# A change to a kernel

A Trainium2 kernel in raw Bass. Each change is traced through the code before it is run; then its result is given, and at the end why.

## The inputs

From the reference program:

~~~python
D_MODEL = 1024
BATCH = 1
SEQ = 1024
DEPTH = 1
D_MIX = D_MODEL
C_CONV = D_MIX // 4
C_POOL = D_MIX // 4
C_ATTN = D_MIX - C_CONV - C_POOL
DIFF_HEADS = 4
DIFF_HEAD_DIM = C_ATTN // (2 * DIFF_HEADS)
CONV_WIDTH = 31
POOL_WINDOWS = (2, 4, 8, 16)
POOL_GROUP = C_POOL // len(POOL_WINDOWS)
N_IN = 2 * C_CONV + C_POOL + 3 * C_ATTN
N_EXPERT_GROUPS = 4
EXPERTS_PER_GROUP = 4
N_EXPERTS = N_EXPERT_GROUPS * EXPERTS_PER_GROUP
D_EXPERT = D_MODEL // 4
MOE_TOP_K = 2
ATTN_BLOCK = 128
NORM_EPS = 1e-6
DEPTH_2 = 2
PLE_DIM = 256
EPS = 1e-6
MLA_HEADS = 4
MLA_Q_RANK = 384
MLA_KV_RANK = 256
MLA_NOPE = 128
MLA_ROPE = 64
MLA_V = 128
MLA_WIDTH = MLA_HEADS * MLA_V
ROPE_THETA = 10000.0
Q_BLOCK = 128
GLA_HEADS = 4
GLA_DK = 64
GLA_DV = 128
GLA_WIDTH = GLA_HEADS * GLA_DV
GLA_GATE_RANK = 16
GLA_TAU = 16.0
GLA_CHUNK = 64
D_MIX_2 = MLA_WIDTH + GLA_WIDTH
D_IN = sum(IN_SPLITS)
_drawn_inputs = setup_inputs
def setup_inputs(seed=0):
    out = dict(first_inputs(seed))
    for name, value in second_inputs(seed + 1).items():
        if name != "x":
            out[name + "_2"] = value
    return out
def setup_inputs(seed=0):
    import zlib
    import numpy as np
    out = dict(_drawn_inputs(seed))
    spreads = {}
    factors = {'conv_b': 3.333,
     'conv_ln_g': 4.686,
     'conv_ln_b': 5.549,
     'conv_pw_b': 3.004,
     'pool_scale': 4.021,
     'q_norm_g': 4.034,
     'k_norm_g': 3.552,
     'attn_sub_norm_g': 2.822,
     'router_g_b': 7.978,
     'router_e_b': 8.0,
     'ln_mix_2': 3.304,
     'mla_q_norm_2': 8.0,
     'mla_kv_norm_2': 8.0,
     'gla_b_gate_fwd_2': 4.463,
     'gla_b_gate_bwd_2': 4.271,
     'gla_out_norm_2': 6.697,
     'ple_norm_2': 8.0,
     'final_norm_2': 2.791}
    for name, (base, spread) in spreads.items():
        noise = np.random.default_rng([zlib.crc32(name.encode()), seed]).standard_normal(out[name].shape)
        drawn = base * np.exp(spread * noise) if base else spread * noise
        out[name] = __import__('jax').numpy.asarray(drawn.astype(out[name].dtype))
    for name, factor in factors.items():
        out[name] = (out[name] * factor).astype(out[name].dtype)
    return out
~~~

## The kernel

This version passes the check below. Parts that the changes do not touch are left out, as marked.

~~~python
from contextlib import ExitStack
import numpy as np
import concourse.bass as bass
from concourse import mybir
F32 = mybir.dt.float32
F32R = mybir.dt.float32r
I32 = mybir.dt.int32
U32 = mybir.dt.uint32
ALU = mybir.AluOpType
ACT = mybir.ActivationFunctionType
AX = mybir.AxisListType
ds = bass.ds
P = 128
S = 1024
D = 1024
NT = S // P
KD = D // P
HALF = 512
EPS = 1e-6
TAPS = 31
# ... lines 21 to 25 left out
PADP = 16
# ... lines 27 to 37 left out
V_AG, V_FG, V_CB, V_LG, V_LB, V_PB, V_PS, V_QG, V_KG, V_SG, V_FR, V_CW = 0, 8, 16, 18, 20, 22, 24, 26, 27, 28, 29, 37
NV1 = V_CW + 2 * TAPS
L_MIX, L_PLE, L_QN, L_KVN, L_GB, L_GO = 0, 8, 16, 19, 21, 25
# ... lines 41 to 60 left out
    def link(self, ins):
        self.n += 1
        ins.then_inc(self.semaphore, 1)
        self.eng.wait_ge(self.semaphore, self.base + self.n)
def settle(eng, semaphore):
    eng.sem_inc(semaphore, 1)
def accumulate(pe, o, pairs):
    last = len(pairs) - 1
    for i, (l, r) in enumerate(pairs):
        mm = pe.matmul(o, l, r, start=(i == 0), stop=(i == last))
    return mm
def accumulate_split(pe, o, parts, before=None):
    last = len(parts) - 1
    for i, (lh, ll, rh, rl) in enumerate(parts):
# ... lines 75 to 78 left out
        mm = pe.matmul(o, ll, rh, start=False, stop=(i == last))
    return mm
def program(nc, A, out):
    ctx = ExitStack()
    with ctx:
# ... lines 84 to 92 left out
        MIX = sb("MIX", [P, KD, S])
# ... lines 94 to 96 left out
        xn = sb("xn", [P, 2, D])
# ... lines 98 to 128 left out
        ident = sb("ident", [P, P])
        ones = sb("ones", [P, P])
        vec1 = sb("vec1", [P, NV1])
# ... lines 132 to 134 left out
        eps = sb("eps", [P, 1])
# ... lines 136 to 139 left out
        rope_w = sb("rope", [P, S + PADP])
# ... lines 141 to 147 left out
        pwb = small[:, 256:512].rearrange("p (c n) -> p c n", c=2)
        marks = sb("marks", [P, 48])
        ps = ctx.enter_context(nc.psum_tensor("ps", [P, 8, HALF], F32))
        psf = ps[:, :, :].rearrange("p b n -> p (b n)")
        def bank(b, n=HALF, at=0):
            return ps[:, b, at:at + n]
# ... lines 154 to 161 left out
        MXf = MIX[:, :, :].rearrange("p k t -> p (k t)")
# ... lines 163 to 165 left out
            return flat[:, i * S:(i + n) * S]
        u_pad = Hf[:, 0:2108].rearrange("p (c t) -> p c t", c=2)
        y_cv = Hf[:, 2108:4156].rearrange("p (c t) -> p c t", c=2)
        sq_cv = Hf[:, 0:2048].rearrange("p (c t) -> p c t", c=2)
        sig_g = Hf[:, 2108:4156].rearrange("p (c t) -> p c t", c=2)
        p_pad = Hf[:, 4156:6236].rearrange("p (c t) -> p c t", c=2)
# ... lines 172 to 178 stand in the diff
        qn = X[:, 9216:10240].rearrange("p (b n) -> p b n", b=2)
        V1 = WFf.rearrange("p (t n) -> p t n", t=NT)
        sS = [[slot(HTf, i) for i in range(3)], [slot(HTf, i) for i in (3, 4)]]
        ATb = slot(HTf, 5, 2).rearrange("p (b k q) -> p b k q", b=2, k=8)
# ... lines 183 to 188 stand in the diff
        TURNS = [sum(b // 4 + 1 for _, b in BLOCKS[:g]) for g in range(NB + 1)]
        qsum = stat[:, 0:16].rearrange("p (b g) -> p b g", b=2)
        qrs = stat[:, 16:32].rearrange("p (b g) -> p b g", b=2)
        lam4 = stat[:, 32:40]
        sm = sb("sm", [P, 4, 16])
        cpw = xn[:, 0, 512:1024].rearrange("p (k n) -> p k n", k=2)
# ... lines 195 to 233 left out
        wd = MXf[:, 0:4096].rearrange("p (b k n) -> p b k n", b=2, k=2)
# ... lines 235 to 237 left out
        in_row = slot(MXf, 6, 2).rearrange("p (c n) -> p c n", c=16)
# ... lines 239 to 241 left out
        hg = MXf[:, 4096:6144].rearrange("p (b n) -> p b n", b=2)
        hg_step = MXf[:, 4096:6144].rearrange("p (b n k) -> p b k n", b=2, k=KD)
# ... lines 244 to 253 left out
        hgT = MXf[:, 6144:8192].rearrange("p (b k n) -> p b k n", b=2, k=KD)
# ... lines 255 to 262 left out
        ks, Asum, Af, Ab = (MIX[:, i, :] for i in range(4))
# ... lines 264 to 273 left out
        sq_kv = [xn[:, 1, :], slot(X, 8)]
# ... lines 275 to 280 left out
        p_tok = [a.rearrange("p (t c) -> p t c", t=NT) for a in (slot(X, 3, 2), slot(MXf, 0, 2))]
        wpp = [a.rearrange("p (c n) -> p c n", c=2) for a in (slot(X, 5, 2), slot(MXf, 2, 2))]
# ... lines 283 to 290 left out
        kr0 = xn[64:P, 1, :]
# ... lines 292 to 319 left out
        b_w, b_ready, b_evac = sems("b_w", 3), sem("b_ready"), sems("b_evac", 2)
# ... lines 321 to 323 left out
        cv_dve, pool_d = sem("cv_dve"), sem("pool_d")
        pl_ready, pl_evac = sem("pl_ready"), sem("pl_evac")
        ln_pe, ln_dve, ln_act = sem("ln_pe"), sem("ln_dve"), sem("ln_act")
        pw_ready, pw_evac = sem("pw_ready"), sem("pw_evac")
        lam_e, padded = sem("lam_e"), sem("padded")
        pw_in = sem("pw_in")
        s_ready, s_max, s_neg, e_ready, a_ready, t_ready, at_evac, o_ready, o_cp, o_n, ot_ready, ot_evac = (
# ... lines 331 to 380 left out
        def nt_act(act, N, t, ready, stored=None, squares=None, scale=True):
            if t < NT:
# ... lines 383 to 387 left out
                act.activation(xn[:, t % 2, :] if squares is None else squares, H[:, t, :], ACT.Square, accum_out=ss[:, t:t + 1]).then_inc(n_ss, 1)
            if t >= 1 and scale:
# ... lines 390 to 393 left out
                act.activation(xn[:, (t - 1) % 2, :], H[:, t - 1, :], ACT.Copy, scale=rs[:, t - 1:t]).then_inc(n_xn, 1)
# ... lines 395 to 416 left out
        def part_hi(act, to, of):
            act.activation(to, of, ACT.Copy).then_inc(wh_ready, 1)
# ... lines 419 to 436 left out
        def ht_hi(act, t):
            act.wait_ge(n_ht, ht_ready(0, t + 1))
            ts = slice(t * P, (t + 1) * P)
            act.activation(HTr[:, :, ts], MIX[:, :, ts], ACT.Copy).then_inc(mx_hi, 1)
        def ht_lo(dve, t):
            dve.wait_ge(mx_hi, t + 1)
            ts = slice(t * P, (t + 1) * P)
            dve.tensor_tensor(MIXr[:, :, ts], MIX[:, :, ts], HTr[:, :, ts].bitcast(F32), ALU.subtract).then_inc(mx_lo, 1)
# ... lines 445 to 456 left out
        def mix1_hi(act, t):
            ts = slice(t * P, (t + 1) * P)
            act.activation(HTr[:, :, ts], MIX[:, :, ts], ACT.Copy).then_inc(mx_hi, 1)
        def mix1_lo(dve, t):
            dve.wait_ge(mx_hi, NT + t + 1)
            ts = slice(t * P, (t + 1) * P)
            dve.tensor_tensor(MIXr[:, :, ts], MIX[:, :, ts], HTr[:, :, ts].bitcast(F32), ALU.subtract).then_inc(mx_lo, 1)
# ... lines 464 to 480 left out
        def proj_piece(pe, r, i):
# ... lines 482 to 486 left out
            accumulate(pe, bank(proj_banks[r] + i % 2), [(pT[r][:, c, t * P:(t + 1) * P], wpp[r][:, c, n * HALF:(n + 1) * HALF]) for c in range(2)]).then_inc(pg_ready, 1)
        def proj_evac(act, r, i):
            t, n = i // 2, i % 2
            act.wait_ge(pg_ready, r * 2 * NT + i + 1)
            act.activation(proj[r][:, t, n * HALF:(n + 1) * HALF], bank(proj_banks[r] + i % 2), ACT.Copy).then_inc(pg_sg, 1)
# ... lines 492 to 521 left out
        def _(sp):
# ... lines 523 to 530 left out
            for u in range(6):
                c, kind = u // 3, u % 3
                if u == 3:
                    with nc.allow_non_contiguous_dma(reason="gains and biases, one value a partition"):
# ... lines 535 to 546 left out
                        sp.wait_ge(padded, 1)
                        for g in range(4):
                            r = slice(64 * (g % 2), 64 * (g % 2) + 64)
                            sp.dma_start(pwb[r, g // 2, r], A["pool_w"][0, g]).then_inc(pw_in, 16)
# ... lines 551 to 556 left out
            for b in range(3):
# ... lines 558 to 561 left out
                if b == 1:
                    sp.wait_ge(b_ready, 2)
                    sp.dma_start(cpw, A["conv_pw_w"][0].rearrange("(k p) n -> p k n", p=P)).then_inc(pw_in, 16)
# ... lines 565 to 567 left out
            sp.wait_ge(pw_ready, 4)
            sp.wait_ge(pl_ready, 4)
            for t in range(NT):
                sp.dma_start(H[:, t, :], A["x"][0, t * P:(t + 1) * P, :]).then_inc(x_in[t], 16)
            sp.wait_ge(o_ready, HEADS * NT)
# ... lines 573 to 587 left out
            with sp.Fori(0, NT // 2) as i:
                for p in range(2):
                    sp.wait_ge(n_xn, i * 2 + (NT + p + 1))
                    sp.dma_start(xn_dram[ds((i * 2 + p) * P, P), :], xn[:, p, :]).then_inc(xn_st[p], 16)
# ... lines 592 to 698 left out
        def _(pool):
# ... lines 700 to 703 left out
            pool.memset(ones[:, :], 1.0).then_inc(idready, 1)
            pool.memset(mhalf[:, :], -0.5)
            pool.memset(eps[:, :], EPS).then_inc(idready, 1)
            pool.memset(vec2[:, LAYERS, :], 0.0)
            pool.memset(pwb[:, :, :], 0.0).then_inc(padded, 1)
# ... lines 709 to 720 left out
            for c in range(2):
# ... lines 722 to 729 left out
                for lo, ww in ((0, wA), (64, wB)):
# ... lines 731 to 735 left out
                    last = pool.tensor_tensor(pp[r, 2 * PADP:W0], ww[r, 2 * PADP:W0], pp[r, 2 * PADP:W0], ALU.subtract)
                    chain.link(last)
            pool.sem_inc(pool_d, 1)
            for q in range(NB):
                o, ssq, rsq = on[:, q % 3, :], sm[:, q % 4, 8:9], sm[:, q % 4, 9:10]
                pool.wait_ge(o_cp, q + 1)
# ... lines 742 to 752 left out
            pool.wait_ge(o_ready, HEADS * NT)
# ... lines 754 to 804 left out
            def layer(L):
# ... lines 806 to 820 left out
                pool.memset(MIX[:, 2:4, :], 0.0).then_inc(z_ready, 1)
# ... lines 822 to 862 left out
        def _(act):
            with nc.allow_non_contiguous_dma(reason="a gain, one value a partition"):
                act.dma_start(vec1[:, V_AG:V_AG + 8], A["attn_norm_g"][0].rearrange("(c p) -> p c", p=P)).then_inc(ag_in, 16)
            for t in range(NT):
                nt_act(act, 0, t, lambda t: (x_in[t], 16), squares=psf[:, 6 * HALF:8 * HALF], scale=False)
# ... lines 868 to 882 left out
            act.wait_ge(padded, 3)
            for c in range(2):
                for half in range(2):
                    n = 6 * c + half
                    act.wait_ge(b_ready, n + 1)
                    act.activation(sig_g[:, c, half * HALF:(half + 1) * HALF], bank(n % 2), ACT.Sigmoid).then_inc(b_evac[n % 2], 1)
# ... lines 889 to 892 left out
                for half in range(2):
                    n = 6 * c + 4 + half
                    act.wait_ge(b_ready, n + 1)
                    act.activation(p_pad[:, c, PADP + half * HALF:PADP + (half + 1) * HALF], bank(n % 2), ACT.Copy).then_inc(b_evac[n % 2], 1)
# ... lines 897 to 900 left out
            act.activation(lam4[:, 2:4], lam4[:, 0:2], ACT.Exp).then_inc(lam_e, 1)
            for n in range(3 * NT):
                act.wait_ge(c_ready, n + 1)
                if n < 2 * NT:
# ... lines 905 to 907 left out
                    act.activation(qtok[:, n % 2, :], bank(n % 2), ACT.Copy)
                    act.activation(xn[:, n % 2, 0:HALF], bank(n % 2), ACT.Square).then_inc(c_evac, 1)
                else:
                    act.activation(V1[:, n - 2 * NT, :], bank(n % 2), ACT.Copy).then_inc(c_evac, 1)
                if n < NT:
                    c_hi(act, 1, n)
# ... lines 914 to 943 stand in the diff
                    for j in range(b // 4 + 1):
                        act.wait_ge(t_ready, TURNS[q] + j + 1)
                        if q >= 2:
                            act.wait_ge(o_ready, q - 1)
                        k = min(4, b + 1 - 4 * j)
                        act.activation(ATb[:, q % 2, 4 * j:4 * j + k, :], quads(4 + j)[:, 0:k, :], ACT.Copy).then_inc(at_evac, 1)
                if g < NB:
                    W = (BLOCKS[g][1] + 1) * P
                    for m in range(2):
                        act.wait_ge(s_neg, 2 * g + m + 1)
                        w = sS[m][g % (3 - m)][:, 0:W]
                        act.activation(w, w, ACT.Exp, bias=sm[:, g % 4, 2 + m:3 + m], accum_out=sm[:, g % 4, 4 + m:5 + m]).then_inc(e_ready, 1)
                if g >= 3:
                    q = g - 3
                    act.wait_ge(o_ready, q + 1)
                    if q >= 3:
                        act.wait_ge(ot_ready, q - 2)
                    act.activation(on[:, q % 3, :], bank(6, P, (q % 4) * P), ACT.Copy, scale=sm[:, q % 4, 6:7])
                    if q >= 1:
                        act.wait_ge(o_cp, q)
                    act.activation(osq, bank(6, P, (q % 4) * P), ACT.Square, scale=sm[:, q % 4, 6:7], accum_out=sm[:, q % 4, 8:9]).then_inc(o_cp, 1)
                if NB - NT <= g < NB:
                    o_hi(act, 0, g - (NB - NT))
            act.wait_ge(ot_evac, NB)
            for t in range(3):
                mix1_hi(act, t)
            for t in range(NT):
                if t + 3 < NT:
                    mix1_hi(act, t + 3)
# ... lines 973 to 975 left out
            for half in range(2):
                act.wait_ge(rt_ready, half + 1)
                act.activation(lgT[:, half * HALF:(half + 1) * HALF], bank(half), ACT.Copy).then_inc(rt_cp, 1)
            proj_turn_evac(act, 1, 0)
            act.wait_ge(rx, 1)
            act.activation(ge, ge, ACT.Exp).then_inc(rx, 1)
            proj_turn_evac(act, 1, 1)
            act.wait_ge(rx, 3)
            act.activation(le, le, ACT.Exp).then_inc(rx, 1)
# ... lines 985 to 988 left out
            def gate_up_hi(i, o):
                p = o % 2
                act.wait_ge(m_wgu[p], i * 32 + (32 * (o // 2) + 32))
                for g in range(2):
                    act.activation(wgu_hi[:, g, :, :], wgu[:, p, g, K0:KD, :], ACT.Copy).then_inc(m_gh, 1)
            def rows_hi_of(i, o):
                act.wait_ge(m_ht, i * 2 + (o + 1))
                act.activation(hgT_hi[:, :, :], hgT[:, o % 2, K0:KD, :], ACT.Copy).then_inc(m_xh, 1)
            def down_hi(i, o):
                p = o % 2
                act.wait_ge(m_wd[p], i * 16 + (16 * (o // 2) + 16))
                for k in range(2):
                    act.activation(wd_hi[:, k, :], wd[:, p, k, :], ACT.Copy).then_inc(m_dh, 1)
            def expert_act(i, o):
                t = i * 2 + o
                if has(i, o - 1):
                    act.wait_ge(m_at, t)
                    wait_past(act, m_dn, i * 2 + (o - 1))
                    act.activation(act_hi[:, :, :], quads(4)[:, 0:2, :], ACT.Copy).then_inc(m_aT, 1)
# ... lines 1008 to 1014 left out
                if has(i, o - 1):
# ... lines 1016 to 1018 left out
                    act.activation(yb[:, p, :], psf[:, 6 * HALF:8 * HALF], ACT.Copy).then_inc(m_y, 1)
# ... lines 1020 to 1030 left out
            def rows_hi(act, L, t):
                act.wait_ge(n_ht, ht_ready(L * 2 + 2, t + 1))
                ts = slice(t * P, (t + 1) * P)
                act.activation(HTr[:, :, ts], MIX[:, :, ts], ACT.Copy).then_inc(mx_hi, 1)
# ... lines 1035 to 1038 left out
            def layer(L):
                hc = Chain(act, act_chain, L * PER)
                def unit_hi(u):
                    w, n = 1 - u % 2, UNITS[u][3]
                    act.wait_ge(u_w[u % 2], L * 16 * W_LAYER[u % 2] + 16 * W_SOFAR[u])
                    act.activation(wu_hi[:, w, :, 0:n], WF[:, w, :, 0:n], ACT.Copy).then_inc(uh_ready, 1)
# ... lines 1045 to 1051 left out
                def evac(kind, i, between=None):
                    u = UI[(kind, i)]
                    for half in range(2):
                        hs = slice(half * HALF, (half + 1) * HALF)
                        act.wait_ge(u_ready, L * 2 * NU + 2 * u + half + 1)
                        if kind == "kl":
                            for to, at, m in ((0, 0, 64), (64, 32, 32), (96, 0, 32)):
                                act.activation(krr[to:to + m, hs], ps[at:at + m, half, :], ACT.Copy)
                            act.wait_ge(lz_ready, L * 2 + 1)
                            act.activation(lr_rows[64:P, hs], ps[64:P, half, :], ACT.Copy).then_inc(lr_hi, 1)
                        if kind in ("gq", "gk"):
                            if i == 1:
                                act.wait_ge(*gla(L, "q", 1))
                            dup, scale = (q_dup, 64 ** -0.5) if kind == "gq" else (k_dup, 1.0)
                            for h in range(2):
                                for r in range(2):
                                    o = act.activation(dup[h][64 * r:64 * r + 64, hs], ps[64 * h:64 * h + 64, half, :], ACT.Copy, scale=scale)
                        if kind == "gv":
                            o = act.activation(gv[i % 2][:, hs], bank(half), ACT.Copy)
# ... lines 1071 to 1074 left out
                        if kind in ("cq", "ckv"):
# ... lines 1076 to 1079 left out
                            if (kind, i) == ("ckv", 1):
                                act.wait_ge(*gla(L, "done", 3))
                            to, sq = (c_q, sq_q) if kind == "cq" else (c_kv, sq_kv)
# ... lines 1083 to 1090 left out
                    if kind == "gv":
                        for half in range(2):
                            act.wait_ge(v_tp, L * 8 + (2 * i + half + 1))
                            act.activation(gv[i % 2][:, half * HALF:(half + 1) * HALF], bank(half), ACT.Copy).then_inc(v_ev, 1)
                def gate(h):
# ... lines 1096 to 1098 left out
                    for half in range(2):
                        hs, bias = slice(half * HALF, (half + 1) * HALF), vl[:, L_GB + h:L_GB + h + 1]
# ... lines 1101 to 1104 left out
                    act.activation(gt, gt, ACT.Ln, bias=ones[:, 0:1]).then_inc(g_act, 1)
                def exps(h):
# ... lines 1107 to 1110 left out
                    act.activation(gt, gt, ACT.Exp, scale=-1 / 16.0).then_inc(g_act, 1)
                    act.wait_ge(*gla(L, "d", h))
                    act.activation(la, la, ACT.Exp, scale=1 / 16.0).then_inc(g_act, 1)
# ... lines 1114 to 1116 left out
                    act.activation(decay, lasts, ACT.Exp, scale=1 / 16.0).then_inc(g_act, 1)
# ... lines 1118 to 1124 left out
                def square(h):
                    act.wait_ge(*gla(L, "o", h))
                    if h >= 1:
                        act.wait_ge(*gla(L, "done", h - 1))
# ... lines 1129 to 1131 left out
                def inv_rms(to, b, width, done):
# ... lines 1133 to 1135 left out
                    act.activation(to, to, ACT.Exp, scale=-0.5).then_inc(done, 1)
# ... lines 1137 to 1158 left out
                def latent_hi(i):
                    act.wait_ge(l_c, L * 2 + 1)
                    act.activation(cq_hi[:, i, :], c_q[i], ACT.Copy).then_inc(cqh_ready, 1)
                def up_hi(h):
                    act.wait_ge(uw[h % 2], L * 128 + 64 * (h // 2) + 64)
                    act.activation(uq_hi[h % 2][:, :, :], uq[h % 2], ACT.Copy).then_inc(uqh_ready, 1)
# ... lines 1165 to 1170 left out
                act.activation(kr_hi, kr, ACT.Copy).then_inc(z_ready, 1)
                assert hc.n == PER, hc.n
                def fill(f):
# ... lines 1174 to 1178 left out
                    act.activation(to, bank(f % 2), ACT.Copy).then_inc(fh_ready, 1)
                def weights_hi(i, k):
# ... lines 1181 to 1183 left out
                    act.activation(w_hi[n][:, k, :], WT[:, n, k, :], ACT.Copy).then_inc(wh_ready, 1)
                def mix_hi(t):
                    ts = slice(t * P, (t + 1) * P)
                    act.activation(HTr[:, :, ts], MIX[:, :, ts], ACT.Copy).then_inc(mx_hi, 1)
# ... lines 1188 to 1193 left out
                for g in range(STEPS):
                    if g < 4 * NT:
# ... lines 1196 to 1198 left out
                        act.activation(xn[:, g % 2, :], psf[:, (2 + 2 * (g % 2)) * HALF:(4 + 2 * (g % 2)) * HALF], ACT.Exp, scale=MLA_SCALE,
                                       bias=sm[:, g % 2, 1:2], accum_out=sm[:, g % 2, 2:3]).then_inc(a_e, 1)
# ... lines 1201 to 1205 left out
                    if 1 <= g <= 4 * NT:
# ... lines 1207 to 1210 left out
                        for i in range(2):
                            act.wait_ge(a_t[i], L * 4 * NT + q + 1)
                            act.activation(PTr[G % 2][:, 0, 4 * i:4 * i + 4, (q % 2) * P:(q % 2 + 1) * P], quads(6 + i), ACT.Copy).then_inc(pt_hi, 1)
# ... lines 1214 to 1256 left out
        def _(pe):
# ... lines 1258 to 1272 left out
            for u in range(6):
                pe.wait_ge(wl_ready, u + 1)
                for half in range(2):
                    n, hs = 2 * u + half, slice(half * HALF, (half + 1) * HALF)
                    if n >= 2:
                        pe.wait_ge(b_evac[n % 2], n // 2)
# ... lines 1279 to 1282 left out
            pe.wait_ge(b_evac[0], 6)
            pe.wait_ge(b_evac[1], 6)
            def turn(n):
# ... lines 1286 to 1288 left out
                for h in range(4):
                    tp = pe.transpose(bank(2 + n % 2, P, h * P), qn[:, n % 2, h * P:(h + 1) * P], ident[:, :])
                tp.then_inc(c_tp, 1)
            for n in range(3 * NT):
                blk, t = n // NT, n % NT
                ts = slice(t * P, (t + 1) * P)
                if t == 0 and blk < 2:
                    pe.wait_ge(wl_ready, 6 + (blk + 1) * KD)
                if n >= 2:
                    pe.wait_ge(c_evac, n - 1)
                accumulate_split(pe, bank(n % 2), [(HTr[:, k, ts], MIXr[:, k, ts], wc_hi[blk][:, k, :], WTr[:, blk % 2, k, :]) for k in range(KD)],
# ... lines 1300 to 1337 stand in the diff
                    pe.wait_ge(a_ready, q + 1)
                    if q >= 1:
                        pe.wait_ge(at_evac, TURNS[q])
                    for j in range(b // 4 + 1):
                        for k in range(4 * j, min(4 * j + 4, b + 1)):
                            tp = pe.transpose(bank(4 + j, P, (k % 4) * P), sS[0][q % 3][:, k * P:(k + 1) * P], ident[:, :])
                        tp.then_inc(t_ready, 1)
                if 3 <= g < NB + 3:
                    q = g - 3
                    h, b = BLOCKS[q]
                    pe.wait_ge(at_evac, TURNS[q + 1])
                    if q >= 1:
                        pe.wait_ge(o_cp, q)
                    accumulate(pe, bank(6, P, (q % 4) * P), [(ATb[:, q % 2, k, :], V1[:, k, h * P:(h + 1) * P]) for k in range(b + 1)]).then_inc(o_ready, 1)
                if g >= 5:
                    q = g - 5
                    pe.wait_ge(o_n, q + 1)
                    if q >= 1:
                        pe.wait_ge(ot_evac, q)
                    pe.transpose(bank(7, P, (q % 4) * P), on[:, q % 3, :], ident[:, :]).then_inc(ot_ready, 1)
            pe.wait_ge(ot_evac, NB)
            for n in range(2):
                pe.wait_ge(wl_ready, W_O + (n + 1) * KD)
                for t in range(NT):
                    u, ts = n * NT + t, slice(t * P, (t + 1) * P)
                    if u >= 2:
                        pe.wait_ge(wo_evac, u - 1)
                    if n == 0:
# ... lines 1366 to 1372 left out
            for half in range(2):
# ... lines 1374 to 1376 left out
                accumulate(pe, bank(half), [(WF[:, 0, k, :], HT[:, k, half * HALF:(half + 1) * HALF]) for k in range(KD)]).then_inc(rt_ready, 1)
            pe.wait_ge(rt_cp, 2)
            for t in range(NT):
                tp = pe.transpose(bank(2 + t // 4, P, (t % 4) * P), lgT[:, t * P:(t + 1) * P], ident[:, :])
# ... lines 1381 to 1388 left out
            pe.matmul(bank(7, 16), ones[:, :], upto[:, :, NT - 1:NT].rearrange("p e t -> p (e t)"), start=True, stop=True)
            pe.matmul(place, tri, MM.rearrange("p e t -> p t e"), start=True, stop=False)
            pe.matmul(place, ones[:, :], below.rearrange("p e t -> p t e"), start=False, stop=True).then_inc(rp_ready, 1)
# ... lines 1392 to 1401 left out
            def turn_rows(i, o):
# ... lines 1403 to 1405 left out
                for c in range(KD):
                    tp = pe.transpose(bank(c // 4, P, (c % 4) * P), hg_step[:, p, c, :], ident[:, :])
# ... lines 1408 to 1425 left out
            def turn_act(i, o):
                pe.wait_ge(m_act, i * 2 + (o + 1))
                pe.wait_ge(*m_at_tile(m_al, i, o - 1))
                for k in range(2):
                    tp = pe.transpose(bank(4, P, k * P), act_step[:, o % 2, k, :], ident[:, :])
# ... lines 1431 to 1455 left out
            def layer(L):
# ... lines 1457 to 1494 left out
                def inner(h):
# ... lines 1496 to 1505 left out
                    if h >= 1:
                        pe.wait_ge(*gla(L, "done", h - 1))
# ... lines 1508 to 1528 left out
                def squares(h):
                    pe.wait_ge(*gla(L, "sq", h))
# ... lines 1531 to 1557 left out
                pe.wait_ge(*gla(L, "done", 3))
# ... lines 1559 to 1602 left out
                for g in range(STEPS):
# ... lines 1604 to 1627 left out
                    if 1 <= g <= 4 * NT:
                        q = g - 1
                        pe.wait_ge(a_p, L * 4 * NT + q + 1)
                        for half in range(2):
                            if q >= 1:
                                pe.wait_ge(a_tev[half], L * 4 * NT + q)
                            for k in range(4):
                                tp = pe.transpose(bank(6 + half, P, k * P), xn[:, q % 2, (4 * half + k) * P:(4 * half + k + 1) * P], ident[:, :])
# ... lines 1636 to 1668 left out
        def _(dve):
# ... lines 1670 to 1672 left out
            for t in range(NT + 1):
                if t < NT:
                    dve.wait_ge(n_rs, t + 1)
                    dve.wait_ge(n_tp, t + 1)
                    dve.tensor_scalar(xn[:, t % 2, :], H[:, t, :], rs[:, t:t + 1], None, ALU.mult).then_inc(n_xn, 1)
                if t >= 1:
                    nt_dve(dve, 0, t - 1, vec1[:, V_AG:V_AG + 8], MIX)
# ... lines 1680 to 1688 left out
            dve.memset(p_pad[:, :, 0:PADP], 0.0).then_inc(padded, 1)
            dve.memset(u_pad[:, :, 0:PADC], 0.0).then_inc(padded, 1)
            dve.wait_ge(const_in, 16 * 19)
            chain.link(dve.tensor_scalar(vec1[:, V_QG:V_QG + 1], vec1[:, V_QG:V_QG + 1], DH ** -0.5, None, ALU.mult))
            chain.link(dve.tensor_scalar(vec1[:, V_SG:V_SG + 1], vec1[:, V_SG:V_SG + 1], 1.0 - LAM_INIT, None, ALU.mult))
            for i in range(2):
# ... lines 1695 to 1700 stand in the diff
                    dve.wait_ge(b_ready, n + 1)
                    dve.wait_ge(b_evac[n % 2], 3 * c + 1)
# ... lines 1703 to 1729 stand in the diff
                    if n >= 2:
                        dve.wait_ge(c_rs, n - 1)
                    dve.tensor_reduce(qsum[:, n % 2, :], xn[:, n % 2, 0:HALF].rearrange("p (g d) -> p g d", d=DH), AX.X, ALU.add).then_inc(c_red, 1)
                    if n < NT:
                        c_lo(dve, 1, n)
                    if n == 2 * NT - 1:
# ... lines 1736 to 1742 stand in the diff
                    if q >= 2:
                        dve.wait_ge(c_tp, q - 1)
                    dve.tensor_tensor(qn[:, q % 2, :].rearrange("p (g d) -> p g d", d=DH), qtok[:, q % 2, :].rearrange("p (g d) -> p g d", d=DH),
                                      qrs[:, q % 2, :].unsqueeze(2).to_broadcast([P, 8, DH]), ALU.mult).then_inc(c_qn, 1)
                if n >= 2:
                    q = n - 2
# ... lines 1749 to 1755 stand in the diff
                dve.wait_ge(ln_pe, half + 1)
                for c in range(2):
                    xc = dve.scalar_tensor_tensor(out=y_cv[:, c, hs], in0=bank(4 + half), scalar=-1.0 / 256, in1=y_cv[:, c, hs], op0=ALU.mult, op1=ALU.add)
# ... lines 1759 to 1766 stand in the diff
            dve.wait_ge(c_ready, 3 * NT)
            dve.wait_ge(idready, 4)
            for g in range(NB + 5):
                if g < NB and g % NT == 0:
                    h = BLOCKS[g][0]
# ... lines 1772 to 1774 left out
                if 1 <= g <= NB:
                    q = g - 1
                    W = (BLOCKS[q][1] + 1) * P
                    t = sm[:, q % 4, :]
                    dve.wait_ge(e_ready, 2 * q + 2)
                    chain.link(dve.reciprocal(t[:, 6:8], t[:, 4:6]))
# ... lines 1781 to 1783 left out
                if g < NB:
                    b = BLOCKS[g][1]
                    W = (b + 1) * P
                    for m in range(2):
# ... lines 1788 to 1792 left out
                        dve.tensor_tensor_reduce(sS[m][g % (3 - m)][:, 0:W], psf[:, 2 * m * HALF:2 * m * HALF + W], BH[:, S - P - b * P:S],
                                                 1.0, NEG, ALU.add, ALU.max, sm[:, g % 4, m:m + 1]).then_inc(s_max, 1)
                        dve.wait_ge(s_max, 2 * g + m + 1)
                        dve.tensor_scalar(sm[:, g % 4, 2 + m:3 + m], sm[:, g % 4, m:m + 1], -1.0, None, ALU.mult).then_inc(s_neg, 1)
                if g >= 5:
                    q = g - 5
                    h, b = BLOCKS[q]
                    dve.wait_ge(ot_ready, q + 1)
                    dve.tensor_scalar(MIX[:, 4 + h, b * P:(b + 1) * P], bank(7, P, (q % 4) * P), vec1[:, V_SG:V_SG + 1], None, ALU.mult).then_inc(ot_evac, 1)
# ... lines 1802 to 1805 left out
            for u in range(2 * NT):
# ... lines 1807 to 1815 left out
                if u >= NT + 2:
                    nt_dve(dve, 1, t - 2, vec1[:, V_FG:V_FG + 8])
            for t in (NT - 2, NT - 1):
                nt_dve(dve, 1, t, vec1[:, V_FG:V_FG + 8])
# ... lines 1820 to 1839 left out
            chain.link(dve.reciprocal(g_p, g_sum))
# ... lines 1841 to 1854 left out
            chain.link(dve.reciprocal(den, den))
# ... lines 1856 to 1974 left out
            def layer(L):
# ... lines 1976 to 1979 left out
                def rows_lo(t):
# ... lines 1981 to 1984 left out
                    dve.tensor_tensor(Hr[:, t, :, :], MIX[:, :, ts], HTr[:, :, ts].bitcast(F32), ALU.subtract).then_inc(mx_lo, 1)
# ... lines 1986 to 2048 left out
                def finish(h):
# ... lines 2050 to 2056 left out
                    dve.scalar_tensor_tensor(out=MIX[:, 4 + h, :], in0=sqg, scalar=vl[:, L_GO:L_GO + 1], in1=MIX[:, 4 + h, :], op0=ALU.mult, op1=ALU.mult).then_inc(g_dve, 1)
# ... lines 2058 to 2108 left out
                def mix_lo(j, t):
                    dve.wait_ge(mx_hi, mx_at(L, 1 + j, t))
                    ts = slice(t * P, (t + 1) * P)
                    dve.tensor_tensor(MIXr[:, :, ts], MIX[:, :, ts], HTr[:, :, ts].bitcast(F32), ALU.subtract).then_inc(mx_lo, 1)
# ... lines 2113 to 2117 left out
                for g in range(STEPS):
                    if 1 <= g <= 4 * NT:
# ... lines 2120 to 2122 left out
                        dve.tensor_scalar(xn[:, q % 2, :], xn[:, q % 2, :], sm[:, q % 2, 3:4], None, ALU.mult).then_inc(a_p, 1)
                    if g < 4 * NT:
                        dve.wait_ge(a_s, L * 4 * NT + g + 1)
                        hc.link(dve.tensor_reduce(sm[:, g % 2, 0:1], psf[:, (2 + 2 * (g % 2)) * HALF:(4 + 2 * (g % 2)) * HALF], AX.X, ALU.max))
                        dve.tensor_scalar(sm[:, g % 2, 1:2], sm[:, g % 2, 0:1], -MLA_SCALE, None, ALU.mult).then_inc(a_neg, 1)
# ... lines 2128 to 2206 left out
~~~

## The check

Each version is built for the chip and then run in the instruction-level simulator with its race detector on. The run must end, and the outputs must be finite and agree with the reference within bounds. A version can fail by a data race, a semaphore race, a deadlock, NaN or inf, wrong values, a read of memory that it has not written, or a refusal by the build. The simulator fills memory that was never written with NaN and refuses most reads of bytes that still belong to an earlier tile.

## Change 1, to the kernel above

~~~diff
--- before.py
+++ after.py
@@ -172,7 +172,7 @@
         wA = Hf[:, 6236:7276]
         fix16 = Hf[:, 7276:7292]
         wB = rope_w[:, 0:S + PADP]
-        r_cv = MXf[:, 0:1024]
+        r_cv = xn[:, 1, :]
         qT = X[:, 0:4096].rearrange("p (h t) -> p h t", h=4)
         kT = X[:, 4096:8192].rearrange("p (h t) -> p h t", h=4)
         qtok = X[:, 8192:9216].rearrange("p (b n) -> p b n", b=2)
@@ -183,6 +183,8 @@
         BH = slot(HTf, 7)
         on = xn[:, 0, 0:384].rearrange("p (b q) -> p b q", b=3)
         osq = xn[:, 0, 384:512]
+        LN_SUMS, LN_SQUARES, POOLED, POINTWISE = 2 * NT + 4, 2 * NT + 6, (3, 5), (9, 11)
+        EARLY = (6, 12, 18, 20)
         ORDER = [b for i in range(NT // 2) for b in (NT - 1 - i, i)]
         BLOCKS = [(h, b) for h in range(HEADS) for b in ORDER]
         NB = len(BLOCKS)
@@ -914,30 +916,38 @@
                 if n == 2 * NT - 1:
                     for k in range(KD):
                         c_hi(act, 2, k)
-            for c in range(2):
-                for half in range(2):
-                    n = 2 * c + half
-                    act.wait_ge(pl_ready, n + 1)
-                    act.activation(MIX[:, 2 + c, half * HALF:(half + 1) * HALF], bank(n), ACT.Copy, scale=vec1[:, V_PS + c:V_PS + c + 1]).then_inc(pl_evac, 1)
-            for half in range(2):
-                act.wait_ge(ln_dve, half + 1)
-                for c in range(2):
-                    sq = act.activation(sq_cv[:, c, half * HALF:(half + 1) * HALF], y_cv[:, c, half * HALF:(half + 1) * HALF], ACT.Square)
-                sq.then_inc(ln_act, 1)
-            for half in range(2):
-                act.wait_ge(ln_pe, half + 3)
-                act.activation(r_cv[:, half * HALF:(half + 1) * HALF], bank(6 + half), ACT.Sqrt, scale=1.0 / 256, bias=eps[:, 0:1]).then_inc(ln_act, 1)
+                if n == LN_SUMS + 1:
+                    for half in range(2):
+                        act.wait_ge(ln_dve, half + 1)
+                        for c in range(2):
+                            sq = act.activation(sq_cv[:, c, half * HALF:(half + 1) * HALF], y_cv[:, c, half * HALF:(half + 1) * HALF], ACT.Square)
+                        sq.then_inc(ln_act, 1)
+                if n == LN_SQUARES + 1:
+                    for half in range(2):
+                        act.wait_ge(ln_pe, half + 3)
+                        act.activation(r_cv[:, half * HALF:(half + 1) * HALF], bank(6 + half), ACT.Ln, scale=1.0 / 256, bias=eps[:, 0:1]).then_inc(ln_act, 1)
+                    act.wait_ge(ln_act, 4)
+                    act.activation(r_cv, r_cv, ACT.Exp, scale=-0.5).then_inc(ln_act, 1)
             for half in range(2):
                 act.wait_ge(ln_dve, half + 3)
                 for c in range(2):
                     yy = y_cv[:, c, half * HALF:(half + 1) * HALF]
                     si = act.activation(yy, yy, ACT.Silu, scale=vec1[:, V_LG + c:V_LG + c + 1], bias=vec1[:, V_LB + c:V_LB + c + 1])
                 si.then_inc(ln_act, 1)
-            for n in range(4):
-                half, m = n // 2, n % 2
-                act.wait_ge(pw_ready, n + 1)
-                act.activation(MIX[:, m, half * HALF:(half + 1) * HALF], bank(n), ACT.Identity, bias=vec1[:, V_PB + m:V_PB + m + 1]).then_inc(pw_evac, 1)
+            def pooled(i):
+                c, half = i // 2, i % 2
+                act.wait_ge(pl_ready, i + 1)
+                act.activation(MIX[:, 2 + c, half * HALF:(half + 1) * HALF], bank(1 + 2 * half), ACT.Copy, scale=vec1[:, V_PS + c:V_PS + c + 1]).then_inc(pl_evac, 1)
+            def pointwise(i):
+                half, m = i // 2, i % 2
+                act.wait_ge(pw_ready, i + 1)
+                act.activation(MIX[:, m, half * HALF:(half + 1) * HALF], bank(1 + 2 * m), ACT.Identity, bias=vec1[:, V_PB + m:V_PB + m + 1]).then_inc(pw_evac, 1)
             for g in range(NB + 3):
+                for i in (0, 1):
+                    if g in POOLED:
+                        pooled(2 * POOLED.index(g) + i)
+                    if g in POINTWISE:
+                        pointwise(2 * POINTWISE.index(g) + i)
                 if 2 <= g < NB + 2:
                     q = g - 2
                     b = BLOCKS[q][1]
@@ -1300,38 +1310,47 @@
                                  (lambda k: pe.wait_ge(wl_ready, 6 + 2 * KD + k + 1)) if n == 2 * NT else None).then_inc(c_ready, 1)
                 if 2 <= n < 2 * NT + 2:
                     turn(n - 2)
+                if n == LN_SUMS:
+                    pe.wait_ge(cv_dve, 1)
+                    for half in range(2):
+                        accumulate(pe, bank(4 + half), [(ones[:, :], y_cv[:, c, half * HALF:(half + 1) * HALF]) for c in range(2)]).then_inc(ln_pe, 1)
+                if n == LN_SQUARES:
+                    for half in range(2):
+                        pe.wait_ge(ln_act, half + 1)
+                        accumulate(pe, bank(6 + half), [(ones[:, :], sq_cv[:, c, half * HALF:(half + 1) * HALF]) for c in range(2)]).then_inc(ln_pe, 1)
             pe.wait_ge(c_evac, 3 * NT)
             pe.wait_ge(c_tev, 2 * NT)
-            pe.wait_ge(pool_d, 1)
-            pe.wait_ge(pw_in, 80)
-            for c in range(2):
-                for half in range(2):
-                    pe.matmul(bank(2 * c + half), pwb[:, c, :], p_pad[:, c, PADP + half * HALF:PADP + (half + 1) * HALF], start=True, stop=True).then_inc(pl_ready, 1)
-            pe.wait_ge(cv_dve, 1)
-            for half in range(2):
-                accumulate(pe, bank(4 + half), [(ones[:, :], y_cv[:, c, half * HALF:(half + 1) * HALF]) for c in range(2)]).then_inc(ln_pe, 1)
-            for half in range(2):
-                pe.wait_ge(ln_act, half + 1)
-                accumulate(pe, bank(6 + half), [(ones[:, :], sq_cv[:, c, half * HALF:(half + 1) * HALF]) for c in range(2)]).then_inc(ln_pe, 1)
-            pe.wait_ge(pl_evac, 4)
-            pe.wait_ge(pw_in, 80)
-            for n in range(4):
-                half, m = n // 2, n % 2
-                pe.wait_ge(ln_act, half + 5)
-                accumulate(pe, bank(n), [(cpw[:, c, m * P:(m + 1) * P], y_cv[:, c, half * HALF:(half + 1) * HALF]) for c in range(2)]).then_inc(pw_ready, 1)
-            pe.wait_ge(pw_evac, 4)
+            def pooled(i):
+                c, half = i // 2, i % 2
+                if i == 0:
+                    pe.wait_ge(pool_d, 1)
+                    pe.wait_ge(pw_in, 80)
+                pe.matmul(bank(1 + 2 * half), pwb[:, c, :], p_pad[:, c, PADP + half * HALF:PADP + (half + 1) * HALF], start=True, stop=True).then_inc(pl_ready, 1)
+            def pointwise(i):
+                half, m = i // 2, i % 2
+                pe.wait_ge(ln_act, half + 6)
+                accumulate(pe, bank(1 + 2 * m), [(cpw[:, c, m * P:(m + 1) * P], y_cv[:, c, half * HALF:(half + 1) * HALF]) for c in range(2)]).then_inc(pw_ready, 1)
             for g in range(NB + 5):
                 if g < NB:
                     h, b = BLOCKS[g]
                     W = (b + 1) * P
                     if g >= 1:
                         pe.wait_ge(s_max, 2 * g)
+                    if g - 1 in POOLED:
+                        pe.wait_ge(pl_evac, 2 * POOLED.index(g - 1) + 2)
+                    if g - 1 in POINTWISE:
+                        pe.wait_ge(pw_evac, 2 * POINTWISE.index(g - 1) + 2)
                     for j in range((W + HALF - 1) // HALF):
                         w = min(HALF, W - j * HALF)
                         for m in range(2):
                             r = slice(64 * m, 64 * m + 64)
                             mm = pe.matmul(bank(2 * m + j, w), qT[r, h, b * P:(b + 1) * P], kT[r, h, j * HALF:j * HALF + w], start=True, stop=True)
                     mm.then_inc(s_ready, 1)
+                    for i in (0, 1):
+                        if g in POOLED:
+                            pooled(2 * POOLED.index(g) + i)
+                        if g in POINTWISE:
+                            pointwise(2 * POINTWISE.index(g) + i)
                 if 2 <= g < NB + 2:
                     q = g - 2
                     b = BLOCKS[q][1]
@@ -1695,6 +1714,22 @@
                 chain.link(dve.tensor_tensor(lamt[:, 2 * i, :], lamt[:, 2 * i, :], lamt[:, 2 * i + 1, :], ALU.mult))
                 chain.link(dve.tensor_reduce(lam4[:, i:i + 1], lamt[:, 2 * i, :], AX.X, ALU.add))
             dve.sem_inc(lam_e, 1)
+            PASSES = [(c, j) for c in range(2) for j in range(TAPS)]
+            done = 0
+            def convolve(last):
+                nonlocal done
+                while done < min(last, len(PASSES)):
+                    c, j = PASSES[done]
+                    w = vec1[:, V_CW + TAPS * c + j:V_CW + TAPS * c + j + 1]
+                    uu = u_pad[:, c, j:j + S]
+                    if j == 0:
+                        for half in range(2):
+                            dve.wait_ge(b_evac[half], 3 * c + 2)
+                        o = dve.tensor_scalar(y_cv[:, c, :], uu, w, vec1[:, V_CB + c:V_CB + c + 1], ALU.mult, ALU.add)
+                    else:
+                        o = dve.scalar_tensor_tensor(out=y_cv[:, c, :], in0=uu, scalar=w, in1=y_cv[:, c, :], op0=ALU.mult, op1=ALU.add)
+                    chain.link(o)
+                    done += 1
             for c in range(2):
                 for half in range(2):
                     n = 6 * c + 2 + half
@@ -1703,27 +1738,16 @@
                     dve.tensor_tensor(u_pad[:, c, PADC + half * HALF:PADC + (half + 1) * HALF], bank(n % 2),
                                       sig_g[:, c, half * HALF:(half + 1) * HALF], ALU.mult).then_inc(b_evac[n % 2], 1)
                 if c == 0:
+                    dve.wait_ge(padded, 3)
                     for u in range(3, 6):
                         b_lo(dve, u)
+                        convolve(EARLY[u - 3])
+            convolve(EARLY[3])
             for k in range(KD):
                 c_lo(dve, 0, k)
             dve.wait_ge(lam_e, 2)
             chain.link(dve.tensor_tensor(lam4[:, 4:5], lam4[:, 2:3], lam4[:, 3:4], ALU.subtract))
             chain.link(dve.tensor_scalar(lam4[:, 4:5], lam4[:, 4:5], LAM_INIT, -1.0, ALU.add, ALU.mult))
-            dve.wait_ge(padded, 3)
-            tap = 0
-            def convolve(last):
-                nonlocal tap
-                while tap < min(last, TAPS):
-                    for c in range(2):
-                        w = vec1[:, V_CW + TAPS * c + tap:V_CW + TAPS * c + tap + 1]
-                        uu = u_pad[:, c, tap:tap + S]
-                        if tap == 0:
-                            o = dve.tensor_scalar(y_cv[:, c, :], uu, w, vec1[:, V_CB + c:V_CB + c + 1], ALU.mult, ALU.add)
-                        else:
-                            o = dve.scalar_tensor_tensor(out=y_cv[:, c, :], in0=uu, scalar=w, in1=y_cv[:, c, :], op0=ALU.mult, op1=ALU.add)
-                    chain.link(o)
-                    tap += 1
             for n in range(2 * NT + 2):
                 if n < 2 * NT:
                     dve.wait_ge(c_evac, n + 1)
@@ -1736,7 +1760,7 @@
                         for k in range(KD):
                             c_lo(dve, 2, k)
                     else:
-                        convolve(5 * (n + 1) // 4)
+                        convolve(EARLY[3] + 2 * (n + 1))
                 if 1 <= n <= 2 * NT:
                     q = n - 1
                     dve.wait_ge(c_rs, q + 1)
@@ -1749,7 +1773,7 @@
                     dve.wait_ge(c_tp, q + 1)
                     to, gc = (qT, V_QG) if q < NT else (kT, V_KG)
                     dve.tensor_scalar(to[:, :, (q % NT) * P:(q % NT + 1) * P], quads(2 + q % 2), vec1[:, gc:gc + 1], None, ALU.mult).then_inc(c_tev, 1)
-            convolve(TAPS)
+            convolve(len(PASSES))
             dve.drain().then_inc(cv_dve, 1)
             for half in range(2):
                 hs = slice(half * HALF, (half + 1) * HALF)
@@ -1759,8 +1783,7 @@
                 xc.then_inc(ln_dve, 1)
             for half in range(2):
                 hs = slice(half * HALF, (half + 1) * HALF)
-                dve.wait_ge(ln_act, half + 3)
-                chain.link(dve.reciprocal(r_cv[:, hs], r_cv[:, hs]))
+                dve.wait_ge(ln_act, 5)
                 for c in range(2):
                     yn = dve.tensor_tensor(y_cv[:, c, hs], y_cv[:, c, hs], r_cv[:, hs], ALU.mult)
                 yn.then_inc(ln_dve, 1)
~~~

### Trace

1. The hunks in order.
 - `r_cv` moves from `MXf[:, 0:1024]` to `xn[:, 1, :]`.
 - Constants are added: LN_SUMS=20, LN_SQUARES=22, POOLED=(3,5), POINTWISE=(9,11), EARLY=(6,12,18,20).
 - ACT: the squares go inside the n loop at n=21, and Ln plus Exp (replacing Sqrt) at n=23. Silu stays ahead of the g loop. The `pl` and `pw` evacuations move into the g loop on banks 1 and 3.
 - PE: the sums go to banks 4,5 at n=20 and the squares to banks 6,7 at n=22. The pool and pointwise matmuls follow the scores at odd g.
 - DVE: the convolution becomes channel-major, with 20 passes before the c loop. The reciprocal goes, and the wait becomes `ln_act` 5.

2. `r_cv` in `xn[:, 1, :]`. Other users of xn near it: ACT `Square` into `xn[:, n % 2, 0:HALF]` for n<16, DVE's `tensor_reduce` of it, `cpw` in `xn[:, 0, 512:1024]`, and `on` and `osq` in `xn[:, 0, 0:512]`. Plane 1 is separate from the last three. For n=15, does DVE finish reading before ACT writes Ln at n=23? DVE reduces, then drains for `cv_dve`. PE's sums wait on that, DVE's centring waits on `ln_pe`, and ACT waited for `ln_dve` 1 and 2 at n=21. Ordered. The old place would have collided, since PE still reads `MIXr` at n=23. The next visible writers of plane 1 come after attention, and ACT has by then waited for `ln_dve` 4.

3. The `ln_act` count: squares 1,2; Ln 3,4; Exp 5; Silu 6,7. PE's squares wait 1 and 2. Exp waits 4, which settles ACT's own read-after-write. DVE waits 5 for both halves, and Exp covers all 1024 columns. `pointwise` waits `half + 6`: i=0,1 wait 6 and i=2,3 wait 7. `ln_dve` gives 1,2 from centring and 3,4 from scaling, matching ACT's `half + 1` and `half + 3`. All `ln_act` increments come from ACT alone.

4. The value: Ln(sum/256 + eps), then exp(-0.5·) is the reciprocal root that Sqrt and reciprocal gave. The argument is at least eps, so it stays finite. The Trainium skill's ScalarE page gives exp a bound of 400 ULP, far below a visible error. The Ln in place and the PSUM source in fp32 are ordinary ACTIVATE operands.

5. Does PE at n=20 deadlock on `cv_dve`? DVE's loop ends at n=17 and needs `c_tp` 16, which is `turn(15)`, issued by PE at n=17. DVE also needs `c_evac` 16, given by ACT at n=15. DVE therefore drains without PE reaching n=21. ACT at n=21 waits `c_ready` 22 first. PE's n=21 product waits `c_evac` 20, given by ACT through n=19, and ACT's n=20 trip has no new wait. PE at n=22 needs `c_evac` 21, then `ln_act` 1, from ACT's n=21 block. ACT at n=23 needs `c_ready` 24, for which PE needs `c_evac` 22. No cycle.

6. Banks 4 to 7 in the c loop: c products use 0,1 and turns 2,3. The earlier use of 6,7 is the squares scratch of the first norm, long past. Afterwards, transposes write 4,5 at g=2; PE had waited `ln_act` 2, which follows ACT's wait for `ln_dve` 2, after DVE's reads of banks 4,5. Bank 6 is written at g=3 after `at_evac` TURNS[1], which ACT issues after having waited on `ln_act` 4, so both Ln reads are complete. Bank 7 comes later still.

7. Convolution aliases. `sig_g` and `y_cv` are the same bytes, Hf 2108:4156, with channel 0 in 2108:3132 and channel 1 in 3132:4156. Passes 0 to 30 are channel 0. The three early calls stop at 6, 12 and 18, so they touch only `y_cv[:, 0]`, while ACT may write `sig_g[:, 1]`. Is the gate product of channel 0 complete? Increments of `b_evac[0]` are ACT n=0, DVE n=2, ACT n=4; PE's n=4 needs value 2, so value 2 can only be the DVE product. `b_evac[1]` is alike. The wait is `3 * c + 2` = 2 on both.
 Channel 1 begins at pass 31, waiting for 5: n=6 gives 4, n=8 gives 5. Pass 31 occurs inside the c loop: n=0 goes to 22, n=5 to 32. The channel 1 products are issued before that loop. Closed.

8. The count: n=14 reaches 50, n=15 does the blk 2 low parts, and the last call reaches 62. Each channel gets its tap 0 with bias, then 30 accumulations, each linked before the next. The tap order per channel is the same. The padding wait `padded` 3 now precedes the first pass; printed increments are one from pool and two from DVE, none dependent on later DVE work. `const_in` was waited for before. Do the interleaved `b_lo` calls starve anyone? `b_lo(3)` precedes the first passes, and later ones are only delayed, since passes wait on nothing but `b_evac` 2, already on its way.

9. `sq_cv` covers `u_pad`. ACT's squares wait `ln_dve`, which follows the drain. DVE overwrites `y_cv` with the scaled value only after `ln_act` 5, hence after the squares were read. Closed.

10. Banks 1 and 3 in attention. ORDER is 7,0,6,1,5,2,4,3, so g=3 has b=1, g=5 has b=2, g=9 has b=0, g=11 has b=1. W is at most 384, so scores use banks 0 and 2 only and DVE reads only those. Before writing bank 1 at g=3, PE waited `s_max` 6, so g=2's 896-column reads are over. At g=5, 9 and 11 it is 10, 18 and 22, likewise. The next wide writes: g=4 waits `pl_evac` 2, g=6 waits 4, g=10 waits `pw_evac` 2, g=12 waits 4. Within one g the two pieces go to different banks: `1 + 2 * half` for pool, `1 + 2 * m` for pointwise. ACT reads the same formulas.

11. Progress at those g. ACT at g=3 waits `pl_ready` 1, issued after PE's s(3), needing DVE g=2, which needs `e_ready` 4 from ACT g=1. `pool_d` is signalled before pool's q loop. At g=9, PE first finishes g=8: `at_evac` TURNS[6] and `o_cp` 5 come from ACT g=7, and s(9) needs DVE g=8, which needs `e_ready` 16 from ACT g=7. DVE's slot waits at 1788 to 1792 are left out. No cycle among the printed lines.

12. Destinations. `MIX[:, 2 + c]` and `MIX[:, m]` are written after ACT saw `c_ready` 24, so PE's `MIXr` reads are over. DVE writes only `MIX[:, 4 + h]`. `mix1_hi` reads the planes after `ot_evac` 32; PE waited for `pw_evac` 4 at g=12, which that chain includes. SP loads H after `pw_ready` 4 and `pl_ready` 4, so `y_cv` and `p_pad` are free, and no printed attention wait needs those loads.

13. The removed waits: `pl_evac` 4 and `pw_evac` 4 before the loop are replaced at g=6 and g=12; `pw_in` 80 is kept at the first pool matmul and covers `cpw` later. Two `chain.link` calls fewer only shift a running count; whether a later base depends on it is in left-out lines.

14. No fault was found. The riskiest new access is the early write of `y_cv[:, 0]` over `sig_g[:, 0]`, closed by `dve.wait_ge(b_evac[half], 3 * c + 2)`; the next is bank 1/3 reuse, closed by the odd-g widths and the `pl_evac` and `pw_evac` waits. The forecast is a pass.

Verdict before the run: it passes the check (chance of passing: 87 in 100).

### Result

The version passed the check. It also gave the right result on a Trainium2 chip.

## Why change 1 passed

A near version failed with a data race:

~~~text
PsumBankConflict: PSUM bank conflict (core 0): DVE READ(ps) and the earlier Activation READ(ps) both use PSUM bank 7, partitions 0-31, and nothing orders them: the earlier instruction is Activation instruction #149 and engine DVE is only synchronized with Activation instructions through #148.
Prior Instruction I-2382 : ACT Activation wait:S[pl_ready]>=3 out=[dt.float32@MIX_set+3072:[[8192, 128], [1, 512]]] in=[dt.float32@ps_set+3584:[[4096, 128], [1, 512]], 0, dt.float32@vec1_set+25:[[99, 128], [1, 1]], 0] func=ActivationFunctionType.Copy  update:S[pl_evac]++1
[cut]
~~~

From that version to this one (the hunks that bear on the fault; 2 others are left out):

~~~diff
--- before.py
+++ after.py
@@ -184,5 +184,5 @@
         on = xn[:, 0, 0:384].rearrange("p (b q) -> p b q", b=3)
         osq = xn[:, 0, 384:512]
-        LN_SUMS, LN_SQUARES, POOLED, POINTWISE = 2 * NT + 4, 2 * NT + 6, 2, 6
+        LN_SUMS, LN_SQUARES, POOLED, POINTWISE = 2 * NT + 4, 2 * NT + 6, (3, 5), (9, 11)
         EARLY = (6, 12, 18, 20)
         ORDER = [b for i in range(NT // 2) for b in (NT - 1 - i, i)]
@@ -938,10 +938,15 @@
                 c, half = i // 2, i % 2
                 act.wait_ge(pl_ready, i + 1)
-                act.activation(MIX[:, 2 + c, half * HALF:(half + 1) * HALF], bank(7), ACT.Copy, scale=vec1[:, V_PS + c:V_PS + c + 1]).then_inc(pl_evac, 1)
+                act.activation(MIX[:, 2 + c, half * HALF:(half + 1) * HALF], bank(1 + 2 * half), ACT.Copy, scale=vec1[:, V_PS + c:V_PS + c + 1]).then_inc(pl_evac, 1)
             def pointwise(i):
                 half, m = i // 2, i % 2
                 act.wait_ge(pw_ready, i + 1)
-                act.activation(MIX[:, m, half * HALF:(half + 1) * HALF], bank(7), ACT.Identity, bias=vec1[:, V_PB + m:V_PB + m + 1]).then_inc(pw_evac, 1)
+                act.activation(MIX[:, m, half * HALF:(half + 1) * HALF], bank(1 + 2 * m), ACT.Identity, bias=vec1[:, V_PB + m:V_PB + m + 1]).then_inc(pw_evac, 1)
             for g in range(NB + 3):
+                for i in (0, 1):
+                    if g in POOLED:
+                        pooled(2 * POOLED.index(g) + i)
+                    if g in POINTWISE:
+                        pointwise(2 * POINTWISE.index(g) + i)
                 if 2 <= g < NB + 2:
                     q = g - 2
@@ -964,12 +969,8 @@
                     if q >= 3:
                         act.wait_ge(ot_ready, q - 2)
-                    act.activation(on[:, q % 3, :], bank(6, P, (q % 2) * P), ACT.Copy, scale=sm[:, q % 4, 6:7])
+                    act.activation(on[:, q % 3, :], bank(6, P, (q % 4) * P), ACT.Copy, scale=sm[:, q % 4, 6:7])
                     if q >= 1:
                         act.wait_ge(o_cp, q)
-                    act.activation(osq, bank(6, P, (q % 2) * P), ACT.Square, scale=sm[:, q % 4, 6:7], accum_out=sm[:, q % 4, 8:9]).then_inc(o_cp, 1)
-                if 0 <= g - POOLED < 4:
-                    pooled(g - POOLED)
-                if 0 <= g - POINTWISE < 4:
-                    pointwise(g - POINTWISE)
+                    act.activation(osq, bank(6, P, (q % 4) * P), ACT.Square, scale=sm[:, q % 4, 6:7], accum_out=sm[:, q % 4, 8:9]).then_inc(o_cp, 1)
                 if NB - NT <= g < NB:
                     o_hi(act, 0, g - (NB - NT))
@@ -1326,15 +1326,9 @@
                     pe.wait_ge(pool_d, 1)
                     pe.wait_ge(pw_in, 80)
-                else:
-                    pe.wait_ge(pl_evac, i)
-                pe.matmul(bank(7), pwb[:, c, :], p_pad[:, c, PADP + half * HALF:PADP + (half + 1) * HALF], start=True, stop=True).then_inc(pl_ready, 1)
+                pe.matmul(bank(1 + 2 * half), pwb[:, c, :], p_pad[:, c, PADP + half * HALF:PADP + (half + 1) * HALF], start=True, stop=True).then_inc(pl_ready, 1)
             def pointwise(i):
                 half, m = i // 2, i % 2
-                if i == 0:
-                    pe.wait_ge(pl_evac, 4)
-                else:
-                    pe.wait_ge(pw_evac, i)
                 pe.wait_ge(ln_act, half + 6)
-                accumulate(pe, bank(7), [(cpw[:, c, m * P:(m + 1) * P], y_cv[:, c, half * HALF:(half + 1) * HALF]) for c in range(2)]).then_inc(pw_ready, 1)
+                accumulate(pe, bank(1 + 2 * m), [(cpw[:, c, m * P:(m + 1) * P], y_cv[:, c, half * HALF:(half + 1) * HALF]) for c in range(2)]).then_inc(pw_ready, 1)
             for g in range(NB + 5):
                 if g < NB:
@@ -1343,4 +1337,8 @@
                     if g >= 1:
                         pe.wait_ge(s_max, 2 * g)
+                    if g - 1 in POOLED:
+                        pe.wait_ge(pl_evac, 2 * POOLED.index(g - 1) + 2)
+                    if g - 1 in POINTWISE:
+                        pe.wait_ge(pw_evac, 2 * POINTWISE.index(g - 1) + 2)
                     for j in range((W + HALF - 1) // HALF):
                         w = min(HALF, W - j * HALF)
@@ -1349,4 +1347,9 @@
                             mm = pe.matmul(bank(2 * m + j, w), qT[r, h, b * P:(b + 1) * P], kT[r, h, j * HALF:j * HALF + w], start=True, stop=True)
                     mm.then_inc(s_ready, 1)
+                    for i in (0, 1):
+                        if g in POOLED:
+                            pooled(2 * POOLED.index(g) + i)
+                        if g in POINTWISE:
+                            pointwise(2 * POINTWISE.index(g) + i)
                 if 2 <= g < NB + 2:
                     q = g - 2
@@ -1371,9 +1374,5 @@
                     if q >= 1:
                         pe.wait_ge(ot_evac, q)
-                    pe.transpose(bank(6, P, (2 + q % 2) * P), on[:, q % 3, :], ident[:, :]).then_inc(ot_ready, 1)
-                if 0 <= g - POOLED < 4:
-                    pooled(g - POOLED)
-                if 0 <= g - POINTWISE < 4:
-                    pointwise(g - POINTWISE)
+                    pe.transpose(bank(7, P, (q % 4) * P), on[:, q % 3, :], ident[:, :]).then_inc(ot_ready, 1)
             pe.wait_ge(ot_evac, NB)
             for n in range(2):
~~~

The easiest break is a PSUM bank shared by two readers. ACT now evacuates the pool and pointwise products while DVE works through attention. They use `bank(1 + 2 * half)` and `bank(1 + 2 * m)` at g=3, 5, 9 and 11. There b is 1, 2, 0 and 1, so W is at most 384 and the scores use banks 0 and 2. PE's `s_max` wait clears the earlier wide reads. `pe.wait_ge(pl_evac, 2 * POOLED.index(g - 1) + 2)` and its `pw_evac` twin hold back the next wide scores.

The near version put these products in `bank(7)`. I-2382, waiting `pl_ready` 3 and writing MIX+3072, is `pooled(2)` at g=4. The DVE read is not named. It is likely `bank(7, P, (q % 4) * P)` at g=5: no DVE line differs in the printed hunks (2 are left out), although PE there transposed into bank 6. Its `ot_ready` wait orders it after ACT only as far as `o_cp` 2, the Square just before I-2382, which fits #148 against #149. Now bank 7 belongs in attention only to PE's transposes and DVE's reads. The message states the rule; the Trainium skill's PSUM page agrees that two engines' reads on one bank and quadrant collide.

The trace in hindsight. The forecast was right. Step 10 decided it; its widths, banks and counts recount correctly. Step 6 covers bank 7's earlier Ln reads.
Step 2, "would have collided, since PE still reads `MIXr` at n=23": false; ACT writes Ln after `c_ready` 24, when all 24 products are done, as step 12 says.
Step 4, "The Ln in place": false; Ln reads `bank(6 + half)` and writes `r_cv`; only Exp is in place.
Step 13, "Two `chain.link` calls fewer": false; the convolution goes from 31 links to 62 and two reciprocal links go, net 29 more.
Steps 11 and 13 rested partly on left-out lines (DVE's slot waits, later chain bases); the passing run settles those doubts in the simulator, and the chip run gave the right result.

To carry over. When evacuations move into a loop where another engine reads PSUM, list every reader of each bank, including unchanged lines, and check the widths and the semaphore that orders each pair, read against read too.
